# A change to a kernel

A Trainium2 kernel in Tile. Each change is traced through the code before it is run; then its result is given, and at the end why.

## The inputs

From the reference program:

~~~python
D_MODEL = 1024
BATCH = 1
SEQ = 256
DEPTH = 1
CHUNK = 64
GMLP_BLOCK = 128
GMLP_GROUPS = 4
GMLP_WIDTH = D_MODEL
GMLP_GROUP_DIM = GMLP_WIDTH // GMLP_GROUPS
SB_HEADS = 16
SB_HEAD_DIM = 64
SB_WIDTH = SB_HEADS * SB_HEAD_DIM
SB_QBLOCK = 128
D_FF = 2816
N_BRANCHES = 2
D_IN = 2 * GMLP_WIDTH + 3 * SB_WIDTH + N_BRANCHES * D_MODEL
EPS = 1e-6
DEPTH_2 = 2
N_HEADS = 16
HEAD_DIM = D_MODEL // N_HEADS
D_FF_2 = 4 * D_MODEL
N_A_LAYERS = DEPTH_2 // 2
N_B_LAYERS = DEPTH_2 - N_A_LAYERS
MOBA_BLOCK = 256
MOBA_TOPK = 3
MOBA_Q_CHUNK = 16
FOX_Q_BLOCK = 128
RMS_EPS = 1e-6
NEG_INF = -1e30
_drawn_inputs = setup_inputs
def setup_inputs(seed=0):
    out = dict(first_inputs(seed))
    for name, value in second_inputs(seed + 1).items():
        if name != "x":
            out[name + "_2"] = value
    return out
def setup_inputs(seed=0):
    import zlib
    import numpy as np
    out = dict(_drawn_inputs(seed))
    spreads = {}
    factors = {'b_gate': 5.164,
     'gmlp_ln_g': 4.17,
     'gmlp_ln_b': 3.738,
     'ff2_norm': 2.975,
     'attn_norm_2': 8.0,
     'kv_norm_2': 8.0,
     'mlp_norm_2': 3.553,
     'final_norm_2': 2.854}
    for name, (base, spread) in spreads.items():
        noise = np.random.default_rng([zlib.crc32(name.encode()), seed]).standard_normal(out[name].shape)
        drawn = base * np.exp(spread * noise) if base else spread * noise
        out[name] = __import__('jax').numpy.asarray(drawn.astype(out[name].dtype))
    for name, factor in factors.items():
        out[name] = (out[name] * factor).astype(out[name].dtype)
    return out
~~~

## The kernel

This version passes the check below. Parts that the changes do not touch are left out, as marked.

~~~python
from contextlib import ExitStack
import concourse.bass as bass
import concourse.tile as tile
from concourse import mybir
from concourse._compat import with_exitstack
F32 = mybir.dt.float32
F32R = mybir.dt.float32r
BF = mybir.dt.bfloat16
I32 = mybir.dt.int32
AF = mybir.ActivationFunctionType
OP = mybir.AluOpType
AX = mybir.AxisListType
D = 1024
T = 256
DFF = 2816
# ... lines 16 to 24 stand in the diff
        self.tok, self.stagger = tok, stagger
        self.width = sum(c for _, _, c in srcs)
        self.banks = self.width // 256
        self.kph = 1024 // self.width
        self.ps = None
# ... lines 30 to 36 left out
    w_f_2, b_f_2, mlp_norm_2, w_up_2, w_down_2, final_norm_2,
    out,
):
    nc = tc.nc
# ... lines 41 to 48 stand in the diff
    psum = ctx.enter_context(tc.tile_pool(name="psum", bufs=4, space=bass.MemoryType.PSUM))
    ctx.enter_context(tc.manual_schedule())
    def slot(i, shape, dt=F32, name="slot"):
        return big.tile(shape, dt, name=f"{name}{i}", tag=f"s{i}")
    def temp(dt=F32, name="tmp"):
        return tmps.tile([128, 768], dt, name=name, tag="tmp")
    def bank(ring):
        return psum.tile([128, 512], F32, name=f"ps{ring}", tag=f"ps{ring}")
    def raw32(ap):
        return ap.bitcast(F32)
    def v2(ap):
# ... lines 60 to 117 stand in the diff
            g.ps = [bank(g.ring) for _ in range(g.banks)]
            g.started = [False] * g.banks
        seq = [(h, kl) for h in hs for kl in range(g.kph)]
        def mm(b, dst, lhsT, rhs, stop):
# ... lines 122 to 128 stand in the diff
                col = kl * g.width + nt * 128
                wh, wl = hi_t[h][:, col:col + 128], lo_t[h][:, col:col + 128]
                xh, xl = g.xin(k, nt)
                dst = g.ps[b][:, j * T:(j + 1) * T]
                mm(b, dst, wh, xh, False)
# ... lines 134 to 140 stand in the diff
            xh, xl = xh[:, tok * 128:(tok + 1) * 128], xl[:, tok * 128:(tok + 1) * 128]
            for ch in range(nch):
                col = kl * g.width + ch * 512
                b = tok * nch + ch
                mm(b, g.ps[b], xh, hi_t[h][:, col:col + 512], False)
                mm(b, g.ps[b], xh, lo_t[h][:, col:col + 512], False)
            for ch in range(nch):
                col = kl * g.width + ch * 512
                b = tok * nch + ch
                mm(b, g.ps[b], xl, hi_t[h][:, col:col + 512], last)
        fn, n = (tsm, 2) if g.tok else (ws, g.banks)
# ... lines 152 to 161 left out
    ident = consts.tile([128, 128], F32)
    V.tensor_scalar(ident, jp, 0.0, None, op0=OP.is_equal)
    x_in = slot(0, [128, 2, D], name="xin")
    gains = consts.tile([128, 128], F32)
    V.memset(gains, 0.0)
    def rows(ap, r, n):
# ... lines 168 to 180 stand in the diff
    rows(final_norm, G_FIN, 8)
    rows(attn_norm_2, G_AT, 16)
    rows(kv_norm_2, G_KV, 8)
    rows(mlp_norm_2, G_MLP, 16)
# ... lines 185 to 187 left out
    wf_raw = consts.tile([128, 8, 16], F32)
    bf_col = consts.tile([16, 1], F32)
    S.dma_start(w_s, bass.AP(tensor=gmlp_w_s.tensor, offset=gmlp_w_s.offset,
                             ap=[[128, 128], [128 * 128, 4], [1, 128]]))
    S.dma_start(bs_bc, bass.AP(tensor=gmlp_b_s.tensor, offset=gmlp_b_s.offset,
                               ap=[[0, 128], [128, 4], [1, 128]]))
    S.dma_start(wf_raw, bass.AP(tensor=w_f_2.tensor, offset=w_f_2.offset,
                                ap=[[16, 128], [128 * 16, 8], [1, 16]]))
    S.dma_start(bf_col, bass.AP(tensor=b_f_2.tensor, offset=b_f_2.offset, ap=[[1, 16], [1, 1]]))
    gcol = consts.tile([128, 128], F32)
    gfa = consts.tile([128, 8], F32)
    ones = consts.tile([128, 128], F32)
    V.memset(ones, 1.0)
    eps = consts.tile([128, 1], F32)
    V.memset(eps, EPS)
    one = ones[:, 0:1]
    zero = consts.tile([128, 1], F32)
    V.memset(zero, 0.0)
    xT = consts.tile([128, 8, T], F32)
# ... lines 207 to 234 left out
    def scaled(dst, src, cols, k):
        hh, hl = dst
        S.activation(hh[:, k, :], src, AF.Copy, scale=cols[:, k:k + 1])
        V.scalar_tensor_tensor(hl[:, k, :], src, cols[:, k:k + 1], raw32(hh[:, k, :]),
                               op0=OP.mult, op1=OP.subtract)
# ... lines 240 to 313 stand in the diff
    cur = {}
    def hn_in(k, nt):
        return cur["hn"][0][:, k, :], cur["hn"][1][:, k, :]
# ... lines 317 to 342 stand in the diff
        for i in range(6):
            c0 = 512 * i
            w = min(512, DFF - c0)
            g = add(Group(r, [(wg, c0, w), (wu, c0, w)], 8, hn_in))
            if first is None:
                first = g
                at(g.u0, hidden(name, his, los))
# ... lines 350 to 356 stand in the diff
    ff1 = ffn(A, "ffa", g1, u1, d1, (1, 2, 3), (4, 5, 6))
    def resid_to(g, alpha, bases):
        def f():
            outs = []
            cur["hn"] = hn_tiles()
            outs.append((cur["hn"], bases[0]()))
# ... lines 363 to 369 stand in the diff
    gates = [add(Group((B, A)[i], [(win, 5120 + i * D, D)], 8, hn_in)) for i in range(2)]
    norm_at(gates[0].u0, A, cols=True)
    at(gates[0].u0 + 1, late_consts)
    at(gates[0].u0 + 1, w_s_prep, A)
    lnp = {}
# ... lines 375 to 379 left out
    def gate_evac(g, i, b):
# ... lines 381 to 383 left out
        V.tensor_mul(v2(t[:, :512]), v2(g.ps[b]), bc2(R["bc"]))
        for j in range(2):
            nt = 2 * b + j
            S.activation(cur["gate", i][:, nt, :], t[:, j * T:(j + 1) * T], AF.Sigmoid,
                         bias=gcol[:, G_BG + 8 * i + nt:G_BG + 8 * i + nt + 1])
# ... lines 389 to 391 left out
    gv = add(Group(B, [(win, D, D)], 8, hn_in, tok=True))
    gu = add(Group(A, [(win, 0, D)], 8, hn_in))
    def gv_evac(b):
        if b == 0:
            cur["gv"] = slot(8, [128, 2, D], name="gv")
        t, ch = divmod(b, 2)
# ... lines 398 to 402 left out
        V.tensor_mul(v2(t[:, :512]), v2(gu.ps[b]), bc2(R["bc"]))
        S.activation(cur["u"][:, 2 * b:2 * b + 2, :], v2(t[:, :512]), AF.Gelu)
    def ln_stats():
        mv = smalls.tile([128, 8, 2], F32, name="mv", tag="mv", bufs=1)
        for i in range(8):
            t, g = divmod(i, 4)
            st = smalls.tile([128, 6], F32, name="st", tag="st", bufs=4)
            V.bn_stats(st, cur["gv"][:, t, g * 256:(g + 1) * 256])
            V.bn_aggr(mv[:, i, :], st)
        rs = smalls.tile([128, 8], F32, name="lnr", tag="lnr", bufs=1)
# ... lines 413 to 427 stand in the diff
        for j in range(2):
            ct = 2 * b + j
            for n in range(2):
                PE.matmul(p[:, (2 * j + n) * 128:(2 * j + n + 1) * 128],
                          cur["gv"][:, n, ct * 128:(ct + 1) * 128], wmT[:, b, :], start=True, stop=True)
    def spatial_evac(b):
# ... lines 434 to 436 left out
        V.tensor_add(t[:, :512].rearrange("p (a b) -> p a b", a=4),
                     cur["sp", b].rearrange("p (a b) -> p a b", a=4),
                     bs_bc[:, b, None, :].to_broadcast([128, 4, 128]))
        V.tensor_mul(v2(t[:, :512]), v2(t[:, :512]), cur["u"][:, 2 * b:2 * b + 2, :])
        split(cur["ya"][0][:, 2 * b:2 * b + 2, :], cur["ya"][1][:, 2 * b:2 * b + 2, :], v2(t[:, :512]))
# ... lines 442 to 472 stand in the diff
            at(g.u1, v_evac, g, ch, vslot)
            vs.append(g)
        vs = []
        qk(0)
        qk(1)
        vg(0)
        qk(2)
        vg(1)
        qk(3)
        return qs, vs
# ... lines 483 to 489 stand in the diff
        return us
# ... lines 491 to 497 stand in the diff
            PE.matmul(O[64 * h:64 * h + 64, 0:256], vv[:, 0, c:c + 64], w[:, h * 384:h * 384 + 256],
                      start=True, stop=False, skip_group_check=True)
        for h in range(2):
            c = (2 * p + h) * 64
# ... lines 502 to 508 stand in the diff
                rw = slice(64 * h, 64 * h + 64)
                PE.matmul(banks[h][:, c:c + n], left[i][rw, cl:cl + 128], right[j][rw, cr:cr + n],
                          start=start and i + j == 0, stop=i == 1, skip_group_check=True)
    sb = {}
    def stick_1(ring, p):
        qh, ql, kh, kl = qk_of(p)
        hb = [bank(ring), bank(ring)]
        sb[p] = hb
        scores(hb, 0, 256, (kh, kl), (qh, ql), 0, 0, True)
        scores(hb, 256, 128, (kh, kl), (qh, ql), 128, 128, False)
        a = temp(name="za")
        for h in range(2):
            PE.matmul(v2(hb[h])[:, :, 0:128], identb, maskS, start=False, stop=True, skip_group_check=True)
# ... lines 522 to 537 stand in the diff
        for h in range(2):
            o = h * 384
            for i, s in enumerate(sb[p, "s"]):
                PE.matmul(hb[h][:, :384], tri, s[:, o:o + 384], start=False, stop=False, skip_group_check=True)
            for i, s in enumerate(sb[p, "s"]):
                PE.matmul(hb[h][:, 128:256], nones, s[:, o + 256:o + 384], start=False, stop=i == 1,
# ... lines 544 to 561 stand in the diff
        V.tensor_mul(ga, ga, v2(g.ps[b]))
    for i, g in enumerate(brA):
        for b in range(2):
# ... lines 565 to 582 stand in the diff
        scores(hb, 0, 256, (qh, ql), (kh, kl), 128, 0, True)
        scores(hb, 256, 128, (qh, ql), (kh, kl), 0, 0, False)
# ... lines 585 to 592 stand in the diff
                                       accum_out=mx[:, 2 * h + j:2 * h + j + 1])
        V.tensor_scalar(mx, mx, -1.0, None, op0=OP.mult)
        sb[p, "s"] = (s, mx)
    def soft_2(p):
        s, mx = sb[p, "s"]
        sm = smalls.tile([128, 4], F32, name="sm", tag="smx", bufs=3)
        V.memset(sm, 0.0)
# ... lines 600 to 607 stand in the diff
        s = sb[p, "s"][0]
        w = temp(name="pw")
        for h in range(2):
            o = h * 384
            PE.transpose(hb[h][:, 0:128], s[:, o + 256:o + 384], ident)
            PE.transpose(hb[h][:, 128:256], s[:, o:o + 128], ident)
            PE.transpose(hb[h][:, 256:384], s[:, o + 128:o + 256], ident)
# ... lines 615 to 622 stand in the diff
    def fox_bias(h, bt):
        ncb = cur["ncb"][h // 8][:, h % 8, :]
        ct = cur["ct"]
        V.scalar_tensor_tensor(bt[:, :256], ncb, ct[:, 1, h:h + 1], maskA[:, :256], op0=OP.add, op1=OP.add)
# ... lines 627 to 637 stand in the diff
        for i in range(4):
            g = add(Group(r, [(w, D * i, D)], 8, hn_in))
            if i == 0:
                at(g.u0, hidden(name, his, los))
                norm_at(g.u0, other[r])
            def evac(g=g, i=i, b=0):
                t = temp(name="rl")
# ... lines 645 to 674 stand in the diff
            PE.matmul(p[:, :T], wf[:, 0, k, :], h, start=k == 0, stop=False, skip_group_check=True)
            PE.matmul(p[:, :T], wf[:, 0, k, :], l, start=False, stop=False, skip_group_check=True)
            PE.matmul(p[:, :T], wf[:, 1, k, :], h, start=False, stop=k == 7, skip_group_check=True)
        fx["p"] = p
# ... lines 679 to 707 stand in the diff
        ct = smalls.tile([128, 2, 16], F32, name="ct", tag="ct", bufs=1)
# ... lines 709 to 718 stand in the diff
                for c, s in enumerate((ch, cl)):
                    PE.matmul(p[:, i * T:(i + 1) * T], sel[:, h, :], s[:, :T], start=c == 0, stop=c == 1,
                              skip_group_check=True)
            dst = cur["ncb"][b // 4][:, 2 * b % 8:2 * b % 8 + 2, :]
            if b % 2:
                V.tensor_copy(dst, v2(p))
# ... lines 725 to 738 stand in the diff
    fin = {}
    def x_back():
        fin["x"] = slot(2, [128, 2, D], name="xtok")
        fin["g"] = big.tile([128, D], F32, name="fing", tag="hnh")
        fin["sq"] = big.tile([128, D], F32, name="finsq", tag="hnl")
        S.dma_start(fin["g"], bass.AP(tensor=final_norm_2.tensor, offset=final_norm_2.offset,
                                      ap=[[0, 128], [1, D]]))
        for b in range(4):
            t, hf = divmod(b, 2)
# ... lines 748 to 752 left out
    def finish():
        for t in range(2):
            ss = smalls.tile([128, 2], F32, name="ss", tag="ss", bufs=2)
            V.memset(ss, 0.0)
            xt = fin["x"][:, t, :]
            for hf in range(2):
                xh = xt[:, hf * 512:(hf + 1) * 512]
                V.tensor_add(xh, xh, last.ps[2 * t + hf])
# ... lines 761 to 767 stand in the diff
                (nc.sync if hf else S).dma_start(
                    bass.AP(tensor=out.tensor, offset=out.offset + t * 128 * D + hf * 512,
                            ap=[[D, 128], [1, 512]]), xh)
# ... lines 771 to 789 stand in the diff
        V.tensor_copy(gcol[:, 8:128], p[:, 8:128])
# ... lines 791 to 797 stand in the diff
    for u in sorted(events):
        assert u < len(units), u
_INS = [
# ... lines 801 to 806 left out
def kernel(**inputs):
# ... lines 808 to 814 left out
    for name in _INS:
        a = _np.ascontiguousarray(inputs[name])
        arrays[f"in_{name}_dram"] = a
        args.append(nc.dram_tensor(f"in_{name}_dram", a.shape, _mybir.dt.from_np(a.dtype), kind="ExternalInput").ap())
    for i, (shape, dtype) in enumerate(_OUTS):
        dt = _mybir.dt.from_np(_np.dtype(dtype))
        args.append(nc.dram_tensor(f"out_{i}_dram", shape, dt, kind="ExternalOutput").ap())
# ... lines 822 to 826 left out
~~~

## The check

Each version is built for the chip and then run in the instruction-level simulator with its race detector on. The run must end, and the outputs must be finite and agree with the reference within bounds. A version can fail by a data race, a semaphore race, a deadlock, NaN or inf, wrong values, a read of memory that it has not written, or a refusal by the build. The simulator fills memory that was never written with NaN and refuses most reads of bytes that still belong to an earlier tile. Tile gives a tile its slot at its first write; tiles of one tag take their slots in the order in which the code first writes them, while other ready work may be reordered; a deadlock over slots is found when the kernel is built.

## Change 1, to the kernel above

~~~diff
--- before.py
+++ after.py
@@ -16,9 +16,9 @@
 DFF2 = 4096
 EPS = 1e-6
 NEG = -1e30
-RAW = 4
-RING = 4
-AHEAD = 2
+RAW = 6
+HI = 5
+LO = 4
 class Group:
     def __init__(self, ring, srcs, ktiles, xin, tok=False, stagger=False):
         self.ring, self.srcs, self.ktiles, self.xin = ring, srcs, ktiles, xin
@@ -41,8 +41,8 @@
     V, S, PE = nc.vector, nc.scalar, nc.tensor
     consts = ctx.enter_context(tc.tile_pool(name="consts", bufs=1))
     raws = ctx.enter_context(tc.tile_pool(name="raws", bufs=RAW))
-    whis = ctx.enter_context(tc.tile_pool(name="whis", bufs=RING))
-    wlos = ctx.enter_context(tc.tile_pool(name="wlos", bufs=RING))
+    whis = ctx.enter_context(tc.tile_pool(name="whis", bufs=HI))
+    wlos = ctx.enter_context(tc.tile_pool(name="wlos", bufs=LO))
     big = ctx.enter_context(tc.tile_pool(name="big", bufs=1))
     tmps = ctx.enter_context(tc.tile_pool(name="tmps", bufs=9))
     smalls = ctx.enter_context(tc.tile_pool(name="smalls", bufs=4))
@@ -60,58 +60,54 @@
         return ap.rearrange("p (a b) -> p a b", a=2)
     def bc2(ap):
         return ap[:, None, :].to_broadcast([128, 2, T])
-    chunks, halves, units, events = [], [], [], {}
+    halves, units, events, before = [], [], {}, {}
     def at(u, fn, *a):
         events.setdefault(int(u), []).append((fn, a))
+    def pre(u, fn, *a):
+        before.setdefault(int(u), []).append((fn, a))
     def add(g):
         g.u0 = len(units)
-        kk = 2 * g.kph
-        nch = g.ktiles // kk
-        for c in range(nch):
-            chunks.append((g, c * kk, kk))
-            hs = []
-            for i in range(2):
-                hs.append(len(halves))
-                halves.append((len(chunks) - 1, i, g, c * kk + i * g.kph))
-            if g.stagger and c == nch - 1:
-                units.append((g, hs))
-            else:
-                units.extend((g, [h]) for h in hs)
+        hs = []
+        for k0 in range(0, g.ktiles, g.kph):
+            hs.append(len(halves))
+            halves.append((g, k0))
+        n = len(hs) - (2 if g.stagger else 0)
+        units.extend((g, [h]) for h in hs[:n])
+        if g.stagger:
+            units.append((g, hs[n:]))
         g.u1 = len(units) - 1
         return g
     raw_t, hi_t, lo_t = {}, {}, {}
-    state = {"split": 0, "dma": 0}
+    state = {"hi": 0, "lo": 0, "dma": 0}
     def issue_dma():
-        c = state["dma"]
-        if c >= len(chunks):
+        h = state["dma"]
+        if h >= len(halves):
             return
         state["dma"] += 1
-        g, k0, kk = chunks[c]
-        t = raws.tile([128, kk, g.width], F32, name="raw", tag="raw")
-        raw_t[c] = t
-        step = 1 if c == 0 else kk
-        for k in range(0, kk, step):
-            off = 0
-            for ap, c0, cols in g.srcs:
-                ld = ap.shape[1]
-                nc.sync.dma_start(
-                    t[:, k:k + step, off:off + cols],
-                    bass.AP(tensor=ap.tensor, offset=ap.offset + (k0 + k) * 128 * ld + c0,
-                            ap=[[ld, 128], [128 * ld, step], [1, cols]]))
-                off += cols
-    def split_to(n):
-        while state["split"] <= min(n, len(halves) - 1):
-            h = state["split"]
-            state["split"] += 1
-            c, i, g, _ = halves[h]
-            src = raw_t[c].rearrange("p k c -> p (k c)")[:, i * 1024:(i + 1) * 1024]
-            hi = whis.tile([128, 1024], F32R, name="whi", tag="whi")
-            lo = wlos.tile([128, 1024], F32R, name="wlo", tag="wlo")
-            hi_t[h], lo_t[h] = hi, lo
-            S.activation(hi, src, AF.Copy)
-            V.tensor_sub(lo, src, raw32(hi))
-            if i == 1:
-                issue_dma()
+        g, k0 = halves[h]
+        t = raws.tile([128, g.kph, g.width], F32, name="raw", tag="raw")
+        raw_t[h] = t
+        off = 0
+        for ap, c0, cols in g.srcs:
+            ld = ap.shape[1]
+            nc.sync.dma_start(
+                t[:, :, off:off + cols],
+                bass.AP(tensor=ap.tensor, offset=ap.offset + k0 * 128 * ld + c0,
+                        ap=[[ld, 128], [128 * ld, g.kph], [1, cols]]))
+            off += cols
+    def split_hi(n):
+        while state["hi"] <= min(n, len(halves) - 1):
+            h = state["hi"]
+            state["hi"] += 1
+            hi_t[h] = whis.tile([128, 1024], F32R, name="whi", tag="whi")
+            S.activation(hi_t[h], raw_t[h].rearrange("p k c -> p (k c)"), AF.Copy)
+    def split_lo(n):
+        while state["lo"] <= min(n, len(halves) - 1):
+            h = state["lo"]
+            state["lo"] += 1
+            lo_t[h] = wlos.tile([128, 1024], F32R, name="wlo", tag="wlo")
+            V.tensor_sub(lo_t[h], raw_t.pop(h).rearrange("p k c -> p (k c)"), raw32(hi_t[h]))
+            issue_dma()
     def unit_mm(u):
         g, hs = units[u]
         if g.ps is None:
@@ -122,7 +118,7 @@
             PE.matmul(dst, lhsT, rhs, start=not g.started[b], stop=stop, skip_group_check=True)
             g.started[b] = True
         def ws(h, kl, b):
-            k = halves[h][3] + kl
+            k = halves[h][1] + kl
             last = k == g.ktiles - 1
             for j in range(2):
                 nt = 2 * b + j
@@ -134,7 +130,7 @@
                 mm(b, dst, wh, xl, False)
                 mm(b, dst, wl, xh, last and j == 1)
         def tsm(h, kl, tok):
-            k = halves[h][3] + kl
+            k = halves[h][1] + kl
             last = k == g.ktiles - 1
             nch = g.width // 512
             xh, xl = g.xin(k, 0)
@@ -168,13 +164,10 @@
         S.dma_start(gains[r:r + n, :], bass.AP(tensor=ap.tensor, offset=ap.offset, ap=[[128, n], [1, 128]]))
     for t in range(2):
         for hf in range(2):
-            (nc.sync if hf == 0 else S).dma_start(
+            nc.sync.dma_start(
                 x_in[:, t, hf * 512:(hf + 1) * 512],
                 bass.AP(tensor=x.tensor, offset=x.offset + t * 128 * D + hf * 512, ap=[[D, 128], [1, 512]]))
-        if t == 0:
-            rows(ff1_norm, 0, 8)
-    for _ in range(RAW):
-        pass
+    rows(ff1_norm, 0, 8)
     G_FF1, G_MIX, G_FF2, G_FIN, G_AT, G_KV, G_MLP, G_BG = 0, 8, 16, 24, 32, 48, 56, 72
     rows(mix_norm, G_MIX, 8)
     rows(ff2_norm, G_FF2, 8)
@@ -240,74 +233,102 @@
     def split(hi, lo, src):
         S.activation(hi, src, AF.Copy)
         V.tensor_sub(lo, src, raw32(hi))
-    def resid(g, alpha, outs):
-        for b in range(4):
+    def resid(g, alpha, outs, banks):
+        for b in banks:
             xb = xT[:, 2 * b:2 * b + 2, :]
             V.scalar_tensor_tensor(xb, v2(g.ps[b]), alpha, xb, op0=OP.mult, op1=OP.add)
             for k in (2 * b, 2 * b + 1):
-                for dst, cols in outs:
-                    scaled(dst, xT[:, k, :], cols, k)
-    def sum_squares(acc, cols=None):
+                for (hh, _), cols in outs:
+                    S.activation(hh[:, k, :], xT[:, k, :], AF.Copy, scale=cols[:, k:k + 1])
+        for b in banks:
+            for k in (2 * b, 2 * b + 1):
+                for (hh, hl), cols in outs:
+                    V.scalar_tensor_tensor(hl[:, k, :], xT[:, k, :], cols[:, k:k + 1], raw32(hh[:, k, :]),
+                                           op0=OP.mult, op1=OP.subtract)
+    R = {}
+    def squares(cols=None):
         sq = []
         for b in range(4):
             t = temp(name="sq")
-            for j in range(2):
-                k = 2 * b + j
-                if cols is None:
-                    if j == 0:
-                        S.activation(v2(t[:, :512]), xT[:, k:k + 2, :], AF.Square)
-                else:
+            if cols is None:
+                S.activation(v2(t[:, :512]), xT[:, 2 * b:2 * b + 2, :], AF.Square)
+            else:
+                for j in range(2):
+                    k = 2 * b + j
                     S.activation(t[:, j * T:(j + 1) * T], xT[:, k, :], AF.Square, scale=cols[:, k:k + 1])
             sq.append(t[:, :512])
-            if b % 2:
-                V.tensor_add(sq[b - 1], sq[b - 1], sq[b])
+        return sq
+    def add_up(acc, sq):
+        V.tensor_add(sq[0], sq[0], sq[1])
+        V.tensor_add(sq[2], sq[2], sq[3])
         V.tensor_add(sq[0], sq[0], sq[2])
         V.tensor_add(acc, sq[0][:, :T], sq[0][:, T:])
-    def inv_sqrt(dst, src, ncol):
-        S.activation(dst, src, AF.Sqrt, bias=eps, scale=1.0 / D)
-        V.reciprocal(dst, dst)
-    R = {}
-    def norm_a(two=False):
-        R["acc"] = smalls.tile([128, 2, T], F32, name="acc", tag="acc", bufs=1)
-        sum_squares(R["acc"][:, 0, :])
+    def norm_at(u, ring, two=False, cols=False):
+        n = 512 if two else T
+        def a():
+            R["sq"] = squares()
+            R["acc"] = smalls.tile([128, 2, T], F32, name="acc", tag="acc", bufs=1)
+        def b():
+            add_up(R["acc"][:, 0, :], R["sq"])
+            if two:
+                R["sq"] = squares(gcol[:, G_FIN:G_FIN + 8])
+        def b2():
+            add_up(R["acc"][:, 1, :], R["sq"])
+        def c():
+            p = bank(ring)
+            R["p"] = p
+            PE.matmul(p[:, :n], ones, R["acc"].rearrange("p a t -> p (a t)")[:, :n], start=True, stop=True)
+            r = smalls.tile([128, T], F32, name="rstd", tag="rstd", bufs=2)
+            S.activation(r, p[:, :T], AF.Sqrt, bias=eps, scale=1.0 / D)
+            R["r"] = r
+        def d():
+            r = R["r"]
+            V.reciprocal(r, r)
+            if two:
+                r2 = smalls.tile([128, T], F32, name="rstd2", tag="rstd", bufs=2)
+                V.tensor_mul(r2, r, r)
+                V.tensor_mul(r2, r2, R["p"][:, T:])
+                S.activation(r2, r2, AF.Sqrt, bias=eps, scale=1.0 / D)
+                R["r2"] = r2
+            else:
+                e(r)
+        def d2():
+            r, r2 = R["r"], R["r2"]
+            V.reciprocal(r2, r2)
+            V.tensor_mul(r2, r2, r)
+            e(r2)
+        def d3(ks):
+            for k in ks:
+                V.scalar_tensor_tensor(xT[:, k, :], xT[:, k, :], gcol[:, G_FIN + k:G_FIN + k + 1], R["r"],
+                                       op0=OP.mult, op1=OP.mult)
+        def e(r):
+            R["bc"] = r
+            if cols:
+                rq = smalls.tile([128, T], F32, name="rq", tag="rq", bufs=1)
+                V.tensor_scalar(rq, r, 0.125, None, op0=OP.mult)
+                R["q"] = rq
+        def f():
+            r = R["bc"]
+            p = bank(ring)
+            for t in range(2):
+                PE.transpose(p[:, t * 128:(t + 1) * 128], r[:, t * 128:(t + 1) * 128], ident)
+            rc = smalls.tile([128, 2], F32, name="rcol", tag="rcol", bufs=2)
+            V.tensor_copy(rc, p[:, :T].rearrange("p (t c) -> p t c", t=2)[:, :, 0])
+            R["col"] = rc
+        at(u + 1, a)
+        at(u + 2, b)
         if two:
-            sum_squares(R["acc"][:, 1, :], gcol[:, G_FIN:G_FIN + 8])
-    def norm_b(ring, two=False, cols=False):
-        p = bank(ring)
-        n = 512 if two else T
-        PE.matmul(p[:, :n], ones, R["acc"].rearrange("p a t -> p (a t)")[:, :n], start=True, stop=True)
-        r = smalls.tile([128, T], F32, name="rstd", tag="rstd", bufs=2)
-        inv_sqrt(r, p[:, :T], T)
+            at(u + 3, b2)
+        v = u + 4 if two else u + 3
+        at(v, c)
+        at(v + 1, d)
         if two:
-            for k in range(8):
-                V.scalar_tensor_tensor(xT[:, k, :], xT[:, k, :], gcol[:, G_FIN + k:G_FIN + k + 1], r,
-                                       op0=OP.mult, op1=OP.mult)
-            r2 = smalls.tile([128, T], F32, name="rstd2", tag="rstd", bufs=2)
-            V.tensor_mul(r2, r, r)
-            V.tensor_mul(r2, r2, p[:, T:])
-            inv_sqrt(r2, r2, T)
-            V.tensor_mul(r2, r2, r)
-            r = r2
-        R["bc"] = r
+            at(v + 2, d2)
+            for i in range(4):
+                at(v + 3 + i, d3, (2 * i, 2 * i + 1))
+            v += 1
         if cols:
-            rq = smalls.tile([128, T], F32, name="rq", tag="rq", bufs=1)
-            V.tensor_scalar(rq, r, 0.125, None, op0=OP.mult)
-            R["q"] = rq
-            at(R["u"] + 1, norm_c, ring)
-    def norm_c(ring):
-        r = R["bc"]
-        p = bank(ring)
-        for t in range(2):
-            PE.transpose(p[:, t * 128:(t + 1) * 128], r[:, t * 128:(t + 1) * 128], ident)
-        rc = smalls.tile([128, 2], F32, name="rcol", tag="rcol", bufs=2)
-        V.tensor_copy(rc, p[:, :T].rearrange("p (t c) -> p t c", t=2)[:, :, 0])
-        R["col"] = rc
-    def norm_at(u, ring, two=False, cols=False):
-        def nb():
-            R["u"] = u + 2
-            norm_b(ring, two, cols)
-        at(u, norm_a, two)
-        at(u + 2, nb)
+            at(v + 2, f)
     def colsof(base, i=0):
         return gcol[:, base + 8 * i:base + 8 * i + 8]
     A, B = "A", "B"
@@ -317,26 +338,36 @@
     def fixed_in(name):
         def f(k, nt):
             h, l = cur[name]
+            assert (id(h), k) in ready, (name, k)
             return h[k // 8][:, k % 8, :], l[k // 8][:, k % 8, :]
         return f
+    ready = set()
     def hidden(name, his, los):
         def mk():
             cur[name] = ([slot(i, [128, 8, T], F32R, name=name + "h") for i in his],
                          [slot(i, [128, 8, T], F32R, name=name + "l") for i in los])
         return mk
-    def put_hidden(name, nt, src):
+    def hid(name, nt):
         h, l = cur[name]
-        hv, lv = h[nt // 8][:, nt % 8:nt % 8 + 2, :], l[nt // 8][:, nt % 8:nt % 8 + 2, :]
-        split(hv, lv, src)
-    def swiglu_evac(g, n0, bg, bu, name):
+        return h[nt // 8][:, nt % 8:nt % 8 + 2, :], l[nt // 8][:, nt % 8:nt % 8 + 2, :]
+    def put_hidden(u, name, nt, src, fin=None):
+        hv, lv = hid(name, nt)
+        def lo():
+            V.tensor_sub(lv, src, raw32(hv))
+            ready.update((id(cur[name][0]), nt + j) for j in range(2))
+        S.activation(hv, src, AF.Copy)
+        pre(u + 1, lo)
+    def swiglu_evac(u, g, n0, bg, bu, name):
         r = bc2(R["bc"])
-        t, u = temp(name="gt"), temp(name="ut")
-        tv, uv = v2(t[:, :512]), v2(u[:, :512])
+        t, w = temp(name="gt"), temp(name="ut")
+        tv, uv = v2(t[:, :512]), v2(w[:, :512])
         V.tensor_mul(tv, v2(g.ps[bg]), r)
+        V.tensor_mul(uv, v2(g.ps[bu]), r)
         S.activation(tv, tv, AF.Silu)
-        V.tensor_mul(uv, v2(g.ps[bu]), r)
-        V.tensor_mul(uv, uv, tv)
-        put_hidden(name, n0, uv)
+        def b():
+            V.tensor_mul(uv, uv, tv)
+            put_hidden(u + 1, name, n0, uv)
+        pre(u + 1, b)
     def ffn(ring, name, wg, wu, wd, his, los):
         other = {A: B, B: A}
         r, first = ring, None
@@ -350,7 +381,7 @@
                 norm_at(g.u0, other[r])
             nb = g.banks // 2
             for b in range(nb):
-                at(g.u1 + b, swiglu_evac, g, 4 * i + 2 * b, b, nb + b, name)
+                at(g.u1 + b, swiglu_evac, g.u1 + b, g, 4 * i + 2 * b, b, nb + b, name)
             r = other[r]
         return add(Group(r, [(wd, 0, D)], DFF // 128, fixed_in(name), stagger=True))
     g1, u1, d1 = ff1_w_gate[0], ff1_w_up[0], ff1_w_down[0]
@@ -363,7 +394,8 @@
             if len(bases) > 1:
                 cur["hn2"] = (slot(6, [128, 8, T], F32R, name="kvh"), slot(7, [128, 8, T], F32R, name="kvl"))
                 outs.append((cur["hn2"], bases[1]()))
-            resid(g, alpha, outs)
+            resid(g, alpha, outs, (0, 1))
+            at(g.u1 + 1, resid, g, alpha, outs, (2, 3))
         at(g.u1, f)
     resid_to(ff1, 0.5, [lambda: colsof(G_MIX)])
     win = w_in[0]
@@ -413,15 +445,16 @@
         S.activation(rs, mv[:, :, 1], AF.Sqrt, bias=eps, scale=1.0)
         V.reciprocal(rs, rs)
         lnp["mv"], lnp["rs"] = mv, rs
-    def ln_apply(t):
-        for g in range(4):
+    def ln_apply(hf, t):
+        for g in (2 * hf, 2 * hf + 1):
             i = 4 * t + g
             xg = cur["gv"][:, t, g * 256:(g + 1) * 256]
             V.tensor_scalar(xg, xg, lnp["mv"][:, i, 0:1], lnp["rs"][:, i:i + 1],
                             op0=OP.subtract, op1=OP.mult)
-        xt = cur["gv"][:, t, :]
-        V.tensor_mul(xt, xt, lnp["t"][:, 0, :])
-        V.tensor_add(xt, xt, lnp["t"][:, 1, :])
+        c = slice(hf * 512, (hf + 1) * 512)
+        xt = cur["gv"][:, t, c]
+        V.tensor_mul(xt, xt, lnp["t"][:, 0, c])
+        V.tensor_add(xt, xt, lnp["t"][:, 1, c])
     def spatial_pe(b):
         p = bank(A)
         cur["sp", b] = p
@@ -442,31 +475,39 @@
     for b in range(4):
         at(gv.u1 + (b + 1) // 2, gv_evac, b)
         at(gu.u1 + (b + 1) // 2, gu_evac, b)
-    at(gu.u1 + 2, ln_stats)
-    for t in range(2):
-        at(gu.u1 + 3 + t, ln_apply, t)
+    pre(gu.u1 + 3, ln_stats)
+    for i in range(4):
+        pre(gu.u1 + 4 + i, ln_apply, i // 2, i % 2)
     for b in range(4):
-        at(gu.u1 + 5 + b // 2, spatial_pe, b)
-        at(gu.u1 + 6 + b // 2, spatial_evac, b)
-    def qk_evac(g, gi, slots):
+        at(gu.u1 + 6 + b // 2 * 2, spatial_pe, b)
+        pre(gu.u1 + 7 + b // 2 * 2, spatial_evac, b)
+    def qk_evac(u, g, gi, slots):
         qk = slot(slots[gi % 2], [128, 4, 2, T], F32R, name="qk")
+        ts = []
+        cur.pop(("qk", gi), None)
         for i in range(2):
-            t = temp(name="qkt")
-            V.tensor_mul(v2(t[:, :512]), v2(g.ps[i]), bc2(R["q"] if i == 0 else R["bc"]))
-            split(qk[:, 2 * i], qk[:, 2 * i + 1], v2(t[:, :512]))
-        cur["qk", gi] = qk
+            t = v2(temp(name="qkt")[:, :512])
+            V.tensor_mul(t, v2(g.ps[i]), bc2(R["q"] if i == 0 else R["bc"]))
+            S.activation(qk[:, 2 * i], t, AF.Copy)
+            ts.append(t)
+        def b():
+            for i in range(2):
+                V.tensor_sub(qk[:, 2 * i + 1], ts[i], raw32(qk[:, 2 * i]))
+            cur["qk", gi] = qk
+        pre(u + 1, b)
     def v_evac(g, ch, s):
         if ch == 0:
             cur["v"] = slot(s, [128, 2, D], name="v")
         for t in range(2):
             S.activation(cur["v"][:, t, ch * 512:(ch + 1) * 512], g.ps[t], AF.Copy, scale=R["col"][:, t:t + 1])
-    def qkv_groups(ring, wq, q0, wk, k0, wv, v0, kin, slots, vslot):
+    def qkv_groups(ring, wq, q0, wk, k0, wv, v0, kin, slots, vslot, wait=0):
         def xin(k, nt):
             return hn_in(k, nt) if nt < 2 else kin(k, nt)
         qs = []
         def qk(gi):
             g = add(Group(ring, [(wq, q0 + 256 * gi, 256), (wk, k0 + 256 * gi, 256)], 8, xin))
-            at(g.u1, qk_evac, g, gi, slots)
+            g.ev = max(g.u1, qs[0].u0 + wait + gi if qs else g.u0 + wait)
+            at(g.ev, qk_evac, g.ev, g, gi, slots)
             qs.append(g)
         def vg(ch):
             g = add(Group(ring, [(wv, v0 + 512 * ch, 512)], 8, kin, tok=True))
@@ -483,7 +524,7 @@
     def pair_units(qs, vs, step, lag, first=1):
         us = []
         for p in range(8):
-            u = max(qs[p // 2].u1 + 1, vs[p // 4].u1 + 1 - lag, qs[0].u1 + first)
+            u = max(qs[p // 2].ev + 1, vs[p // 4].u1 + 1 - lag, qs[0].u0 + first)
             if us:
                 u = max(u, us[-1] + step)
             us.append(u)
@@ -491,7 +532,7 @@
     def qk_of(p):
         qk = cur["qk", p // 2]
         return [qk[:, i, p % 2, :] for i in range(4)]
-    def pv(p, w, O, name):
+    def pv(u, p, w, O, name):
         vv = cur["v"]
         for h in range(2):
             c = (2 * p + h) * 64
@@ -502,7 +543,9 @@
             PE.matmul(O[64 * h:64 * h + 64, 128:256], vv[:, 1, c:c + 64], w[:, h * 384 + 256:h * 384 + 384],
                       start=False, stop=True, skip_group_check=True)
         oh, ol = cur[name]
-        split(oh[0][:, p, :], ol[0][:, p, :], O[:, 0:256])
+        S.activation(oh[0][:, p, :], O[:, 0:256], AF.Copy)
+        V.tensor_sub(ol[0][:, p, :], O[:, 0:256], raw32(oh[0][:, p, :]))
+        ready.add((id(oh), p))
     def scores(banks, c, n, left, right, cl, cr, start):
         for i, j in ((0, 0), (0, 1), (1, 0)):
             for h in range(2):
@@ -522,16 +565,21 @@
             V.tensor_scalar(a[:, h * 384:h * 384 + 384], hb[h][:, :384], 30.0, None, op0=OP.min)
         sb[p, "a"] = a
     def stick_2(p):
-        hb = sb[p]
         a = sb[p, "a"]
         S.activation(a, a, AF.Exp)
         S.activation(a, a, AF.Ln, bias=one)
+    def stick_2b(p):
+        hb = sb[p]
+        a = sb[p, "a"]
         for h in range(2):
             ah = a[:, h * 384:h * 384 + 384]
             V.tensor_max(ah, hb[h][:, :384], ah)
         h, l = temp(F32R, name="sph"), temp(F32R, name="spl")
-        split(h, l, a)
+        S.activation(h, a, AF.Copy)
         sb[p, "s"] = (h, l)
+    def stick_2c(p):
+        h, l = sb[p, "s"]
+        V.tensor_sub(l, sb[p, "a"], raw32(h))
     def stick_3(p):
         hb = sb[p]
         w = temp(name="sw")
@@ -544,18 +592,22 @@
                           skip_group_check=True)
             S.activation(w[:, o:o + 384], hb[h][:, :384], AF.Exp)
         sb[p, "w"] = w
-    def stick_4(p):
-        pv(p, sb[p, "w"], sb[p][0], "yb")
+    def stick_4(u, p):
+        pv(u, p, sb[p, "w"], sb[p][0], "yb")
     qs, vs = qkv_groups(B, win, 2048, win, 3072, win, 4096, hn_in, (6, 8), 5)
     at(qs[0].u1, hidden("yb", (1,), (2,)))
     brA = [add(Group(B, [(w_branch_a[0], 512 * i, 512)], 8,
                      lambda k, nt: (cur["ya"][0][:, k, :], cur["ya"][1][:, k, :]))) for i in range(2)]
     brB = add(Group(B, [(w_branch_b[0], 0, D)], 8, fixed_in("yb"), stagger=True))
-    for p, u in enumerate(pair_units(qs, vs, 2.9, 4, 5)):
+    pus = pair_units(qs, vs, 3, 3, 10)
+    at(pus[0], S.preload_act_table_set, "natural_log_exp_and_others")
+    for p, u in enumerate(pus):
         at(u, stick_1, A, p)
-        at(u + 1, stick_2, p)
+        at(u, stick_2, p)
+        pre(u + 1, stick_2b, p)
+        pre(u + 2, stick_2c, p)
         at(u + 3, stick_3, p)
-        at(u + 4, stick_4, p)
+        at(u + 4, stick_4, u + 4, p)
     def brA_evac(g, i, b):
         n0 = 4 * i + 2 * b
         ga = cur["gate", 0][:, n0:n0 + 2, :]
@@ -565,18 +617,29 @@
             at(g.u1, brA_evac, g, i, b)
     def brB_evac():
         cur["mg"] = ([slot(3, [128, 8, T], F32R, name="mgh")], [slot(4, [128, 8, T], F32R, name="mgl")])
+        ts = []
+        def lo(b):
+            V.tensor_sub(hid("mg", 2 * b)[1], ts[b], raw32(hid("mg", 2 * b)[0]))
+            ready.update((id(cur["mg"][0]), 2 * b + j) for j in range(2))
         for b in range(4):
-            t = temp(name="mt")
-            tv = v2(t[:, :512])
+            tv = v2(temp(name="mt")[:, :512])
             V.tensor_mul(tv, cur["gate", 1][:, 2 * b:2 * b + 2, :], v2(brB.ps[b]))
+            if b:
+                lo(b - 1)
             V.tensor_add(tv, tv, cur["gate", 0][:, 2 * b:2 * b + 2, :])
-            put_hidden("mg", 2 * b, tv)
+            S.activation(hid("mg", 2 * b)[0], tv, AF.Copy)
+            ts.append(tv)
+        lo(3)
     at(brB.u1, brB_evac)
     wout = add(Group(A, [(w_out[0], 0, D)], 8, fixed_in("mg"), stagger=True))
     resid_to(wout, 1.0, [lambda: colsof(G_FF2)])
     ff2 = ffn(B, "ffb", ff2_w_gate[0], ff2_w_up[0], ff2_w_down[0], (5, 6, 7), (8, 0, 1))
     resid_to(ff2, 0.5, [lambda: gfa])
-    def soft_1(ring, p, bias):
+    def soft_0(p, bias):
+        sb[p, "b"] = [temp(name="bt") for _ in range(2)]
+        for h in range(2):
+            bias(2 * p + h, sb[p, "b"][h])
+    def soft_1(ring, p):
         qh, ql, kh, kl = qk_of(p)
         hb = [bank(ring), bank(ring)]
         sb[p] = hb
@@ -585,8 +648,7 @@
         s = temp(name="sc")
         mx = smalls.tile([128, 4], F32, name="mx", tag="mx", bufs=3)
         for h in range(2):
-            bt = temp(name="bt")
-            bias(2 * p + h, bt)
+            bt = sb[p, "b"][h]
             for j, (a, b) in enumerate(((0, 256), (256, 384))):
                 V.tensor_tensor_reduce(s[:, h * 384 + a:h * 384 + b], hb[h][:, a:b], bt[:, a:b], scale=1.0,
                                        scalar=-3e38, op0=OP.add, op1=OP.max,
@@ -600,8 +662,11 @@
         cols = ((0, 256), (256, 384), (384, 640), (640, 768))
         for i, (a, b) in enumerate(cols):
             S.activation(s[:, a:b], s[:, a:b], AF.Exp, bias=mx[:, i:i + 1], accum_out=sm[:, i:i + 1])
+        sb[p, "m"] = sm
+    def soft_2b(p):
+        s, sm = sb[p, "s"][0], sb[p, "m"]
         V.reciprocal(sm, sm)
-        for i, (a, b) in enumerate(cols):
+        for i, (a, b) in enumerate(((0, 256), (256, 384), (384, 640), (640, 768))):
             V.tensor_scalar(s[:, a:b], s[:, a:b], sm[:, i:i + 1], None, op0=OP.mult)
     def soft_3(p):
         hb = sb[p]
@@ -615,8 +680,8 @@
         S.activation(w[:, :384], hb[0][:, :384], AF.Copy)
         V.tensor_copy(w[:, 384:], hb[1][:, :384])
         sb[p, "w"] = w
-    def soft_4(p, name):
-        pv(p, sb[p, "w"], sb[p][0], name)
+    def soft_4(u, p, name):
+        pv(u, p, sb[p, "w"], sb[p][0], name)
     slopes = [2.0 ** (-8.0 * (i + 1) / 16) for i in range(16)]
     def moba_bias(h, bt):
         V.scalar_tensor_tensor(bt[:, :384], dist, -slopes[h], maskA, op0=OP.mult, op1=OP.add)
@@ -627,11 +692,13 @@
         V.scalar_tensor_tensor(bt[:, 256:384], ncb[:, :128], ct[:, 0, h:h + 1], maskA[:, 256:],
                                op0=OP.add, op1=OP.add)
     def soft_attention(qs, vs, ring, name, bias, first):
-        for p, u in enumerate(pair_units(qs, vs, 2, 3, first)):
-            at(u, soft_1, ring, p, bias)
-            at(u + 1, soft_2, p)
+        for p, u in enumerate(pair_units(qs, vs, 2, 2, first)):
+            pre(u, soft_0, p, bias)
+            at(u, soft_1, ring, p)
+            at(u, soft_2, p)
+            pre(u + 1, soft_2b, p)
             at(u + 2, soft_3, p)
-            at(u + 3, soft_4, p, name)
+            at(u + 3, soft_4, u + 3, p, name)
     def mlp(ring, name, w, his, los):
         other = {A: B, B: A}
         r = ring
@@ -645,30 +712,34 @@
                 tv = v2(t[:, :512])
                 V.scalar_tensor_tensor(tv, v2(g.ps[b]), 0.0, bc2(R["bc"]), op0=OP.max, op1=OP.mult)
                 S.activation(tv, tv, AF.Square)
-                put_hidden(name, 8 * i + 2 * b, tv)
+                pre(g.u1 + b + 1, put_hidden, g.u1 + b + 1, name, 8 * i + 2 * b, tv)
             for b in range(4):
-                at(g.u1 + b // 2, evac, g, i, b)
+                at(g.u1 + b, evac, g, i, b)
             r = other[r]
         return r
     wqkv = moba_w_qkv_2[0]
-    qs, vs = qkv_groups(A, wqkv, 0, wqkv, D, wqkv, 2 * D, hn_in, (3, 4), 2)
+    qs, vs = qkv_groups(A, wqkv, 0, wqkv, D, wqkv, 2 * D, hn_in, (3, 4), 2, wait=7)
     norm_at(qs[0].u0, B, two=True, cols=True)
     at(qs[0].u1, hidden("oa", (5,), (6,)))
     wo = add(Group(A, [(w_o_2[0], 0, D)], 8, fixed_in("oa"), stagger=True))
-    soft_attention(qs, vs, B, "oa", moba_bias, 1)
+    soft_attention(qs, vs, B, "oa", moba_bias, 8)
     resid_to(wo, 1.0, [lambda: colsof(G_MLP)])
     r = mlp(B, "ma", w_up_2[0], (7, 8, 0, 1), (2, 3, 4, 5))
     dn = add(Group(r, [(w_down_2[0], 0, D)], 32, fixed_in("ma"), stagger=True))
     resid_to(dn, 1.0, [lambda: colsof(G_AT, 1), lambda: colsof(G_KV)])
     def kv_in(k, nt):
         return cur["hn2"][0][:, k, :], cur["hn2"][1][:, k, :]
-    qs, vs = qkv_groups(A, fox_w_q_2[0], 0, w_kv_2, 0, w_kv_2, D, kv_in, (0, 1), 8)
+    qs, vs = qkv_groups(A, fox_w_q_2[0], 0, w_kv_2, 0, w_kv_2, D, kv_in, (0, 1), 8, wait=5)
     norm_at(qs[0].u0, B, cols=True)
     fx = {}
+    def fox_f0():
+        fx["wf"] = wf = slot(2, [128, 2, 8, 128], F32R, name="wf")
+        nc.gpsimd.memset(raw32(wf), 0.0)
+        split(wf[:, 0, :, 0:16], wf[:, 1, :, 0:16], wf_raw)
+        fx["sel"] = sel = slot(3, [128, 16, 128], F32R, name="sel")
+        V.tensor_copy(sel, ident[:, 0:16, None].to_broadcast([128, 16, 128]))
     def fox_f1():
-        wf = slot(2, [128, 2, 8, 128], F32R, name="wf")
-        V.memset(raw32(wf), 0.0)
-        split(wf[:, 0, :, 0:16], wf[:, 1, :, 0:16], wf_raw)
+        wf = fx["wf"]
         p = bank(B)
         for k in range(8):
             h, l = kv_in(k, 0)
@@ -679,29 +750,36 @@
     def fox_f2():
         f = temp(name="f")
         a = temp(name="fa")
-        V.tensor_mul(f[:16, :T], fx["p"][:16, :T], R["bc"][:16, :])
-        V.tensor_scalar(f[:16, :T], f[:16, :T], bf_col[:, 0:1], None, op0=OP.add)
-        V.tensor_scalar(a[:16, :T], f[:16, :T], -30.0, None, op0=OP.max)
-        S.activation(a[:16, :T], a[:16, :T], AF.Exp, scale=-1.0)
-        S.activation(a[:16, :T], a[:16, :T], AF.Ln, bias=one[:16])
-        V.scalar_tensor_tensor(f[:16, :T], a[:16, :T], -1.0, f[:16, :T], op0=OP.mult, op1=OP.min)
+        V.memset(f[:16, :128], 0.0)
+        V.memset(a[:16, :128], 0.0)
+        fv, av = f[:16, 128:384], a[:16, 128:384]
+        V.tensor_mul(fv, fx["p"][:16, :T], R["bc"][:16, :])
+        V.tensor_scalar(fv, fv, bf_col[:, 0:1], None, op0=OP.add)
+        V.tensor_scalar(av, fv, -30.0, None, op0=OP.max)
+        S.activation(av, av, AF.Exp, scale=-1.0)
+        S.activation(av, av, AF.Ln, bias=one[:16])
+        fx["f"] = (f, a)
+    def fox_f2b():
+        f, a = fx["f"]
+        fv, av = f[:16, 128:384], a[:16, 128:384]
+        V.scalar_tensor_tensor(fv, av, -1.0, fv, op0=OP.mult, op1=OP.min)
         src, dst = f, a
         n = 1
         while n < T:
-            V.tensor_copy(dst[:16, :n], src[:16, :n])
-            V.tensor_add(dst[:16, n:T], src[:16, n:T], src[:16, :T - n])
+            V.tensor_add(dst[:16, 128:384], src[:16, 128:384], src[:16, 128 - n:384 - n])
             src, dst = dst, src
             n *= 2
-        fx["c"] = src
+        fx["c"] = src[:16, 128:384]
     def fox_f3():
-        sel = slot(3, [128, 16, 128], F32R, name="sel")
-        V.tensor_copy(sel, ident[:, 0:16, None].to_broadcast([128, 16, 128]))
-        cpad = temp(name="cpad")
+        fx["cpad"] = cpad = temp(name="cpad")
         V.memset(cpad[:, :512], 0.0)
-        V.tensor_copy(cpad[:16, :T], fx["c"][:16, :T])
+        V.tensor_copy(cpad[:16, :T], fx["c"])
         V.tensor_scalar(cpad[:16, T:512], cpad[:16, :T], -1.0, None, op0=OP.mult)
         ch, cl = temp(F32R, name="cph"), temp(F32R, name="cpl")
         split(ch[:, :T], cl[:, :T], cpad[:, T:512])
+        fx["cc"] = (fx["sel"], ch, cl)
+    def fox_f3b():
+        cpad = fx["cpad"]
         p = bank(B)
         for t in range(2):
             PE.transpose(p[:, t * 128:(t + 1) * 128], cpad[:, t * 128:(t + 1) * 128], ident)
@@ -709,10 +787,9 @@
         V.tensor_copy(ct, p[:, :T].rearrange("p (t c) -> p t c", t=2)[:, :, 0:16])
         cur["ct"] = ct
         cur["ncb"] = [slot(4, [128, 8, T], name="ncb"), slot(5, [128, 8, T], name="ncb")]
-        fx["cc"] = (sel, ch, cl)
     def fox_f4(j):
         sel, ch, cl = fx["cc"]
-        for b in range(4 * j, 4 * j + 4):
+        for b in range(2 * j, 2 * j + 2):
             p = bank(B)
             for i in range(2):
                 h = 2 * b + i
@@ -725,14 +802,18 @@
             else:
                 S.activation(dst, v2(p), AF.Copy)
     u = qs[0].u0
-    at(u + 1, fox_f1)
-    at(u + 3, fox_f2)
-    at(u + 5, fox_f3)
-    at(u + 6, fox_f4, 0)
-    at(u + 7, fox_f4, 1)
-    at(u + 7, hidden("ob", (2,), (3,)))
+    at(u, fox_f0)
+    at(u + 2, fox_f1)
+    at(u + 5, S.preload_act_table_set, "natural_log_exp_and_others")
+    at(u + 5, fox_f2)
+    pre(u + 7, fox_f2b)
+    pre(u + 8, fox_f3)
+    at(u + 8, fox_f3b)
+    for j in range(4):
+        at(u + 9 + j, fox_f4, j)
+    at(u + 11, hidden("ob", (2,), (3,)))
     wo = add(Group(A, [(w_o_2[1], 0, D)], 8, fixed_in("ob"), stagger=True))
-    soft_attention(qs, vs, B, "ob", fox_bias, 6)
+    soft_attention(qs, vs, B, "ob", fox_bias, 12)
     resid_to(wo, 1.0, [lambda: colsof(G_MLP, 1)])
     r = mlp(B, "mb", w_up_2[1], (8, 0, 1, 4), (5, 6, 7, 3))
     last = add(Group(r, [(w_down_2[1], 0, D)], 32, fixed_in("mb"), tok=True, stagger=True))
@@ -761,7 +842,8 @@
                 S.activation(fin["sq"][:, hf * 512:(hf + 1) * 512], xh, AF.Square, accum_out=ss[:, hf:hf + 1])
             r = smalls.tile([128, 1], F32, name="fr", tag="fr", bufs=2)
             V.tensor_add(r, ss[:, 0:1], ss[:, 1:2])
-            inv_sqrt(r, r, 1)
+            S.activation(r, r, AF.Sqrt, bias=eps, scale=1.0 / D)
+            V.reciprocal(r, r)
             for hf in range(2):
                 xh = xt[:, hf * 512:(hf + 1) * 512]
                 V.scalar_tensor_tensor(xh, xh, r, fin["g"][:, hf * 512:(hf + 1) * 512], op0=OP.mult, op1=OP.mult)
@@ -771,19 +853,36 @@
     at(last.u1, finish)
     for _ in range(RAW):
         issue_dma()
-    p = bank(B)
+    p = bank(A)
     PE.transpose(p[:, :128], gains, ident)
     V.tensor_copy(gcol[:, 0:8], p[:, 0:8])
     cur["hn"] = hn_tiles()
+    xps = []
     for b in range(4):
-        p = bank(A)
+        p = bank(B)
+        xps.append(p)
         for j in range(2):
             k = 2 * b + j
             for t in range(2):
                 PE.transpose(p[:, j * T + t * 128:j * T + (t + 1) * 128], x_in[:, t, k * 128:(k + 1) * 128], ident)
-        V.tensor_copy(xT[:, 2 * b:2 * b + 2, :], v2(p))
-        for k in (2 * b, 2 * b + 1):
-            scaled(cur["hn"], xT[:, k, :], gcol, k)
+        for j in range(2):
+            S.activation(cur["hn"][0][:, 2 * b + j, :], p[:, j * T:(j + 1) * T], AF.Copy,
+                         scale=gcol[:, 2 * b + j:2 * b + j + 1])
+        if b == 0:
+            split_hi(0)
+        for j in range(2):
+            k = 2 * b + j
+            V.scalar_tensor_tensor(cur["hn"][1][:, k, :], p[:, j * T:(j + 1) * T], gcol[:, k:k + 1],
+                                   raw32(cur["hn"][0][:, k, :]), op0=OP.mult, op1=OP.subtract)
+        if b == 0:
+            split_lo(0)
+    def x_keep():
+        for b in range(4):
+            if b % 2:
+                V.tensor_copy(xT[:, 2 * b:2 * b + 2, :], v2(xps[b]))
+            else:
+                S.activation(xT[:, 2 * b:2 * b + 2, :], v2(xps[b]), AF.Copy)
+    events.setdefault(0, []).insert(0, (x_keep, ()))
     def all_gains():
         p = bank(B)
         PE.transpose(p[:, :128], gains, ident)
@@ -791,7 +890,10 @@
         V.tensor_mul(gfa, gcol[:, G_FIN:G_FIN + 8], gcol[:, G_AT:G_AT + 8])
     at(4, all_gains)
     for u in range(len(units)):
-        split_to(units[u][1][0] + AHEAD)
+        for fn, a in before.get(u, []):
+            fn(*a)
+        split_hi(units[u][1][0] + HI - 2)
+        split_lo(units[u][1][0] + LO - 2)
         unit_mm(u)
         for fn, a in events.get(u, []):
             fn(*a)
~~~

### Trace

1. The diff in order.
 - Constants and pools: RAW 6, HI 5, LO 4; tags raw, whi, wlo.
 - add/issue_dma/split: chunks of two halves become single halves, `halves[h] = (g, k0)`; a second event table `before` is added.
 - Loads: x entirely on sync, ff1_norm later.
 - resid in two parts; norm_at in stages a to f on psA/psB, acc, rstd, tmp.
 - put_hidden and swiglu_evac deferred; `ready` assertions.
 - ln_apply by column halves; spatial steps moved; qk_evac deferred (slots 6/8, 3/4, 0/1).
 - stick_*, soft_* and pair_units retimed; table preloads.
 - MLP evacuation one bank per unit; fox stages split, scan padded.
 - Startup builds hn straight from PSUM; x_keep fills xT.

2. Space. raws were 4 x 2 x 1024 x 4 = 32 KiB and become 6 x 4 = 24 KiB. whis go from 16 to 20 KiB; wlos stay 16. The net is 4 KiB less per partition.

3. Weight rings. Before unit with first half h, `split_hi(... + HI - 2)` reaches h+3 and takes the slot of h-2; `split_lo(... + LO - 2)` reaches h+2 and also takes that of h-2. Half h-2 was read by an earlier unit. A staggered unit (h, h+1) has both halves split. The unit after it starts at h+2, takes hi h+5 and lo h+4, both over h, already read. Raw: six loads at start, then `raw_t.pop(h)` followed by `issue_dma()` reuses slot h after both its readers. At unit 0 hi 3 needs raw 3, issued. Last trip: `min(n, len(halves) - 1)` stops it. The layout is kl*width+col in both the load and the matmul, and `halves[h][1]` is k0.

4. Startup banks. gcol uses one psA bank, copied out at once. The four `bank(B)` tiles fill psB until x_keep, inserted first in events[0]. Group 0 takes four psA banks. Norm stage c takes psB at unit 3, after x_keep. Squares read xT at unit 1, after it is written. hn low reads p (PSUM) and hn high (SBUF): one PSUM tensor input, legal on VectorE.

5. Does the split resid feed hn late? k 0..3 are written at g.u1, k 4..7 at g.u1+1, the next group's u0 event. A width-1024 group reads k=4 at u0+4, a width-512 group at u0+2. Squares run at u0+1. The old banks 2, 3 are free before norm c at u0+3 and before w_s_prep at u0+1.

6. Hidden tiles. FFN group at u1: products at u1, multiply in pre u1+1, low half in pre u1+2. The last group (nt 20, 21) is ready before the second unit of a down projection that reads k=20 in its last unit. MLP evac b runs at u1+b up to u1+3, low by pre u1+5; dn starts at k=0, and k=24 comes far later. The next group on the same ring starts 9 units after u1, so its four banks are free.

7. norm with two=True at Q: a +1, b +2, b2 +3, c +4, d +5, d2 +6, d3 +7..+10, f +7. The second squares read xT before d3 scales it. r and r2 fill the two rstd slots; r is read to +10 and no rstd is allocated meanwhile. Values match the old chain: 1/sqrt(r*r*sum/D+eps), times r. q0.ev = 7 and q1.ev = 8 read R["q"] set at +6. v0 at unit 8 needs two psA banks: q0's were released at event 7.

8. First attention, Q = gu.u1+1. Groups q0 Q..+3, q1 +4..7, v0 +8..11, q2 +12..15, v1 +16..19, q3 +20..23, brA +24..31, brB +32..38. Stick units are +10, 13, 16, 19, 22, 25, 28, 31. Each holds two psA banks from u to u+4; the next starts at u+3 and the one after at u+6, so four suffice. q2 rewrites slot 6 at +15 after pair 1 at +13; q3 rewrites slot 8 at +23 after pair 3 at +19. V: pair 0 reads at +14, written at +11; pair 4 reads at +26, written at +19. yb k=7 is ready at +35 and read at +38.

9. gv in slot 8. q1's evacuation writes slot 8 in event Q+7. `spatial_pe` for b=2, 3 is at gu.u1+8, also Q+7. Is the order wrong? The spatial `at` calls are registered before `qkv_groups`, so PE's reads are written first. Columns 512..1023 were normalised in pre Q+5 and Q+6; columns 0..511 by pre Q+4, before spatial at Q+5. psA there: two banks at Q+5 evacuated in pre Q+6, two at Q+7 evacuated in pre Q+8, before sticks at +10.

10. lnp["t"]. It was last read in event gu.u1+4 = Q+3 and is now read up to pre Q+6. qk_evac(0) writes slot 6 in event Q+3. If lnp["t"] sat in slot 6, that write would precede its readers and the build would find a deadlock. The line giving its slot is left out; slots 1, 2 and 5 are also compatible with the printed uses (first rewritten at Q+11 or later). This stays open. The u tile cannot be slot 6: its old reads at Q+5 already followed the write at Q+3.

11. MoBA pairs: 10, 12, 14, 16, 18, 20, 24, 26. Each holds two psB banks from u to u+3; pair p+2 starts at u+4 or later. q2 rewrites at 15 after pair 1 at 12; q3 at 23 after pair 3 at 16. wo starts at Q+24 with four psA banks, q3's freed at event 23. Its last unit, 30, reads k 6, 7; pair 7 is ready at 29. Fox pairs: 12, 14, 16, 18, 20, 22, 24, 26; q2 rewrites slot 0 at 15 after pair 1 at 14. Same closing units.

12. Fox gate. fox_f1 at u+2 reads hn2, complete at u. fox_f2 at u+5 reads R["bc"], set at u+4. Scan: both pads `f[:16, :128]` and `a[:16, :128]` are zeroed. n=1 reads columns 127..382; n=128 reads 0..255. Eight trips end with src=f, an inclusive sum, and source and destination differ each trip. The gpsimd memset writes SBUF, which is legal.

13. Is slot 3 lost to "ob"? `hidden("ob", (2,), (3,))` is called at u+11, while fox_f4(3) reads sel at u+12. The first write of the ob low tile is soft_4 at u+15, and a slot is given at first write. ncb heads 12..15 are written at u+12 and first read for pair 6, pre u+24.

14. Temps, nine slots. Fox at pre u+8: f, a, two qkt, cpad, cph, cpl = 7. Stick overlap: h, l, w, next a, plus two qkt = 6. Soft: s, w, two bt, next s, two qkt = 7. Squares: 4. mx and smx (3 each) outlast no third pair.

15. `preload_act_table_set` is a new method. The set named holds exp and ln by the Trainium skill's "ScalarE: Activation LUTs". The Trainium skill does not say whether the builder accepts the call. It writes no tile.

16. Weighing. No printed line shows a failure. The riskiest accesses are gv against q1 in slot 8, closed by registration order at Q+7, and sel against ob in slot 3, closed by the first write at u+15. The remaining doubt is the unseen slot of lnp["t"], which would show as a build deadlock. A pass is forecast.

Verdict before the run: it passes the check (chance of passing: 75 in 100).

### Result

The version passed the check.

## Why change 1 passed

A near version read memory that it had not written, or went out of bounds:

~~~text
RuntimeError: Attempt to read data for sbuf tensor obh2_11463 (id: 1309) accessed memory that's potentially conflicting with
  - wf2_10995 (line 52, id: 1251)
~~~

From that version to this one (the hunks that bear on the fault; 10 others are left out):

~~~diff
--- before.py
+++ after.py
@@ -340,6 +339,8 @@
         def f(k, nt):
             h, l = cur[name]
+            assert (id(h), k) in ready, (name, k)
             return h[k // 8][:, k % 8, :], l[k // 8][:, k % 8, :]
         return f
+    ready = set()
     def hidden(name, his, los):
         def mk():
@@ -543,7 +545,6 @@
         oh, ol = cur[name]
         S.activation(oh[0][:, p, :], O[:, 0:256], AF.Copy)
-        def lo():
-            V.tensor_sub(ol[0][:, p, :], O[:, 0:256], raw32(oh[0][:, p, :]))
-        pre(u + 1, lo)
+        V.tensor_sub(ol[0][:, p, :], O[:, 0:256], raw32(oh[0][:, p, :]))
+        ready.add((id(oh), p))
     def scores(banks, c, n, left, right, cl, cr, start):
         for i, j in ((0, 0), (0, 1), (1, 0)):
@@ -786,5 +790,5 @@
     def fox_f4(j):
         sel, ch, cl = fx["cc"]
-        for b in range(4 * j, 4 * j + 4):
+        for b in range(2 * j, 2 * j + 2):
             p = bank(B)
             for i in range(2):
@@ -805,10 +809,10 @@
     pre(u + 7, fox_f2b)
     pre(u + 8, fox_f3)
-    at(u + 9, fox_f3b)
-    at(u + 10, fox_f4, 0)
-    at(u + 11, fox_f4, 1)
+    at(u + 8, fox_f3b)
+    for j in range(4):
+        at(u + 9 + j, fox_f4, j)
     at(u + 11, hidden("ob", (2,), (3,)))
     wo = add(Group(A, [(w_o_2[1], 0, D)], 8, fixed_in("ob"), stagger=True))
-    soft_attention(qs, vs, B, "ob", fox_bias, 13)
+    soft_attention(qs, vs, B, "ob", fox_bias, 12)
     resid_to(wo, 1.0, [lambda: colsof(G_MLP, 1)])
     r = mlp(B, "mb", w_up_2[1], (8, 0, 1, 4), (5, 6, 7, 3))
~~~

The place that decides is the second output projection. With Q = `qs[0].u0`, the printed group sizes put `wo` at units Q+24 to Q+30. Its staggered last unit Q+30 reads k = 6 and 7 of "ob". Plane 7 is written by `soft_4` of pair 7, and `unit_mm(u)` runs before the events of the same unit.

In this version `soft_attention(qs, vs, B, "ob", fox_bias, 12)` puts the pairs at Q+12, 14, up to 24 and 26. `soft_4` of pair 7 therefore runs at event Q+29, one unit before its reader.

The near version had 13, which gives Q+13, 15, up to 25 and 27. `soft_4` of pair 7 fell at event Q+30, after the matmuls of that unit, with the low half at pre Q+31. PE thus read plane 7 of the high tile in slot 2 while those bytes still belonged to `wf`. The message names exactly `obh2` and `wf2`.

The rule comes from the check: the simulator refuses most reads of bytes that still belong to an earlier tile, this matmul's among them.

Starting at 12 is also safe for the bias tiles. `fox_f3b` runs at Q+8 and `fox_f4` at Q+9 through Q+12, two banks each; the near version's events at Q+9 to Q+11 would have come early enough too, so this move is not what removes the fault. Heads 0 to 3 exist before `soft_0` at pre Q+12, and heads 12 to 15 before pre Q+24. `pv` now writes its low half at once, and `assert (id(h), k) in ready` checks the order at build.

On a chip. No chip run of this version is shown, and a pass in the simulator leaves that open.

The trace in hindsight. The forecast was right. Step 11 decided it: it lists the fox pairs up to 26 and carries over "Its last unit, 30, reads k 6, 7; pair 7 is ready at 29". That is the margin of one unit which the near version lacked. Step 13 supports it with the head order of `ncb`. Step 16 named slots 8 and 3 as riskiest, while the near run failed at the access of step 11. The pass settles step 10's doubt, which rested on a left-out line: the slot of `lnp["t"]` gives no build deadlock. It also settles step 15's: the builder accepts `preload_act_table_set`.

To carry over. When attention stages are shifted against the projection that consumes them, compute the unit of the last pair's write and the unit that reads its plane, remembering that a staggered last unit reads two planes and that `unit_mm` precedes the same unit's events.
